# A change to a kernel

A Trainium2 kernel in Tile. Each change is traced through the code before it is run; then its result is given, and at the end why.

## The inputs

From the reference program:

~~~python
D_MODEL = 1024
BATCH = 1
SEQ = 512
DEPTH = 1
N_META = 16
BLOCK = 128
WINDOW = 128
ATTN_PAD = BLOCK - N_META
ATTN_WIDTH = D_MODEL // 2
HEAD_DIM = 64
N_Q_HEADS = ATTN_WIDTH // HEAD_DIM
N_KV_HEADS = 2
GQA = N_Q_HEADS // N_KV_HEADS
KV_WIDTH = N_KV_HEADS * HEAD_DIM
SSM_WIDTH = D_MODEL - ATTN_WIDTH
SSM_CH = 16
SSM_GROUPS = SSM_WIDTH // SSM_CH
SSM_STATE = 64
DT_MIN = 0.001
DT_MAX = 0.1
IN_WIDTH = ATTN_WIDTH + 2 * KV_WIDTH + SSM_WIDTH
PEER_HEADS = 8
PEER_N_KEYS = 128
PEER_EXPERTS = PEER_N_KEYS * PEER_N_KEYS
PEER_TOPK = 16
PEER_DK = 256
PEER_HALF = PEER_DK // 2
PEER_CHUNK = 256
NORM_EPS = 1e-6
MASK_VALUE = -1e30
DEPTH_2 = 2
GROUP_WIDTH = 256
MIX_WIDTH = 4 * GROUP_WIDTH
Q_BLOCK = 128
EPS = 1e-6
D_FF = 2816
A_HEADS = 4
A_HEAD_DIM = 64
IDX_HEADS = 8
IDX_DIM = 32
TOPK_MAX = 256
REL_BUCKETS = 32
REL_MAX_DIST = 128
B_HEADS = 4
B_KEY_DIM = 32
B_VAL_DIM = 64
B_GATE_RANK = 16
B_GATE_TAU = 16.0
B_CHUNK = 64
C_CHANNELS = 256
C_KERNEL = 31
D_HEADS = 4
def setup_inputs(seed=0):
    out = dict(first_inputs(seed))
    for name, value in second_inputs(seed + 1).items():
        if name != "x":
            out[name + "_2"] = value
    return out
def setup_inputs(seed=0):
    import zlib
    import numpy as np
    out = dict(_drawn_inputs(seed))
    spreads = {}
    factors = {'q_norm_g': 2.953,
     'attn_sinks': 6.046,
     'ssm_a_re': 8.0,
     'ssm_glu_b': 4.38,
     'attn_out_g': 2.693,
     'a_q_norm_2': 8.0,
     'a_k_norm_2': 8.0,
     'rel_bias_2': 4.38,
     'b_gate_bias_2': 3.465,
     'b_out_norm_2': 4.038,
     'c_dw_b_2': 4.219,
     'c_norm_2': 3.323,
     'd_qa_norm_2': 8.0,
     'd_kva_norm_2': 5.023,
     'd_q_norm_2': 8.0,
     'd_k_norm_2': 8.0,
     'ffn2_norm_2': 2.821}
    for name, (base, spread) in spreads.items():
        noise = np.random.default_rng([zlib.crc32(name.encode()), seed]).standard_normal(out[name].shape)
        drawn = base * np.exp(spread * noise) if base else spread * noise
        out[name] = jnp.asarray(drawn.astype(out[name].dtype))
    for name, factor in factors.items():
        out[name] = (out[name] * factor).astype(out[name].dtype)
    return out
~~~

## The kernel

This version passes the check below. Parts that the changes do not touch are left out, as marked.

~~~python
import math
from contextlib import ExitStack, contextmanager
import numpy as np
import concourse.bass as bass
import concourse.tile as tile
from concourse import mybir
from concourse._compat import with_exitstack
F32 = mybir.dt.float32
F32R = mybir.dt.float32r
I32 = mybir.dt.int32
U32 = mybir.dt.uint32
AF = mybir.ActivationFunctionType
OP = mybir.AluOpType
# ... lines 14 to 16 left out
P = 128
D = 1024
NCH = 8
T = 512
# ... lines 21 to 64 left out
    A = dict(zip(("cst", "cst1"), constants()))
# ... lines 66 to 96 left out
class Net:
    def __init__(self, ctx, tc, A):
        self.tc, self.nc, self.A, self.ctx = tc, tc.nc, A, ctx
# ... lines 100 to 102 left out
        self.dram = ctx.enter_context(tc.tile_pool(name="dram", bufs=1, space=DRAM))
# ... lines 104 to 112 left out
    def c(self, name):
        a, b = CST[name] if name in CST else CST1[name]
        return (self.cst if name in CST else self.cst1)[:, a:b]
# ... lines 116 to 121 left out
    def nm(self, s):
        self.n += 1
        return f"{s}_{self.n}"
    def ps(self, tag=None, label="ps"):
        self.turn += 1
        return self.psum.tile([P, 512], F32, tag=tag or self.ptag or BANKS[self.turn % 4], name=self.nm(label if tag or not self.ptag else self.label))
    @contextmanager
    def banks(self, tag, label, scratch=None):
        old = self.ptag, self.label, self.scratch
        self.ptag, self.label, self.scratch = tag, label, scratch
        yield
        self.ptag, self.label, self.scratch = old
# ... lines 134 to 137 left out
    def split(self, src, hi, lo):
        self.nc.scalar.activation(hi, src, AF.Copy)
        self.nc.vector.tensor_tensor(lo, src, hi.bitcast(F32), op=OP.subtract)
    def load_w(self, pool, dram_ap, n, tag, bufs=2, q=None, sub=None):
# ... lines 142 to 159 left out
    def tok_rstd(self, pool, ssq, n, scale=1.0):
        nc = self.nc
        V = nc.vector
# ... lines 163 to 167 left out
        nc.scalar.activation(r, r, AF.Exp, scale=-0.5)
# ... lines 169 to 174 left out
        ps = self.ps()
# ... lines 176 to 188 left out
class Block1:
    def __init__(self, net, hT):
        self.net, self.nc, self.tc, self.A, self.hT = net, net.nc, net.tc, net.A, hT
    def run(self):
        net, nc = self.net, self.nc
# ... lines 194 to 215 left out
    def lw(self, dram, sub=None):
        net, nc, w = self.net, self.nc, self.w
        raw, hi, lo = (w.tile([P, 512], dt, tag=t, name=net.nm(t), bufs=3)
                       for t, dt in (("wr", F32), ("wh", F32R), ("wl", F32R)))
        nc.sync.dma_start(raw, dram)
        nc.scalar.activation(hi, raw, AF.Copy)
        (sub or nc.vector).tensor_tensor(lo, raw, hi.bitcast(F32), op=OP.subtract)
        return [a.rearrange("p (c m) -> p c m", c=4) for a in (hi, lo)]
    def load_x(self):
        net, nc, w = self.net, self.nc, self.w
        V = nc.vector
# ... lines 227 to 243 left out
        net, nc, w, m = self.net, self.nc, self.w, self.m
        ss, sm = net.ps("pd", "ssx"), net.ps("pd", "ssm")[:, :NM]
# ... lines 246 to 253 left out
        for o, n, ps in ((0, NM, sm), (NM, T, ss)):
# ... lines 255 to 257 left out
    def params(self):
        net, nc, p = self.net, self.nc, self.e
        V, G = nc.vector, nc.gpsimd
# ... lines 261 to 264 left out
        self.sd = p.tile([P, 32, 16], F32, name="sd")
# ... lines 266 to 276 left out
        def exp(d, x):
# ... lines 278 to 293 left out
        V.tensor_scalar(ph, th, 0.5, None, op0=OP.mult)
# ... lines 295 to 300 left out
        V.scalar_tensor_tensor(sn, n1, 1.0, ph, op0=OP.add, op1=OP.mult)
        horner(z, [(-1.0) ** i / math.factorial(2 * i) for i in range(1, 8)], cs)
        V.tensor_scalar(cs, cs, 1.0, None, op0=OP.add)
        V.tensor_mul(cs, cs, sn)
        V.tensor_scalar(cs, cs, 2.0, None, op0=OP.mult)
# ... lines 306 to 367 left out
        V, un, t, cmul, pair = self.nc.vector, self.un, self.ut, self.cmul, self.pair
# ... lines 369 to 381 left out
        for dst, src in ((q, u), (u, q), ([ph8[:, 0, :, 0], ph8[:, 1, :, 0]], u)):
# ... lines 383 to 394 left out
    def proj(self, b, tag, n):
        net = self.net
        ws = [self.lw(self.A["w1"][b, k], self.nc.gpsimd if k and b < 2 else None) for k in range(2)]
        out = [(o, m, net.ps(tag, "proj")[:, :m]) for o, m in (((0, 264), (264, 264)) if n == 528 else ((NM, T),))]
# ... lines 399 to 405 left out
    def inputs(self):
        net, nc, p = self.net, self.nc, self.p
        self.U = p.tile([P, 32, NB], F32, name="U")
        ud = net.dram.tile([512, 8 * NB], F32, name="ud")
        src = ud.rearrange("(g c) (s b) -> s c g b", c=16, s=8)
# ... lines 411 to 424 left out
    def maps(self):
        net, nc, p = self.net, self.nc, self.p
        V, G = nc.vector, nc.gpsimd
        ident = net.c("ident")
        self.QT = self.big("QT")[:, :4096].rearrange("p (g k) -> p g k", g=32)
        kps = self.kps = net.ps("pd", "km")
# ... lines 431 to 457 left out
    def kernel_map(self):
        net, nc, p = self.net, self.nc, self.p
        V, G = nc.vector, nc.gpsimd
# ... lines 461 to 463 left out
        V.tensor_tensor(kmf, kmf, self.kps, op=OP.add)
# ... lines 465 to 468 left out
    def states(self):
        net, nc, w = self.net, self.nc, self.w
        V, G = nc.vector, nc.gpsimd
# ... lines 472 to 504 left out
    def outputs(self):
        net, nc, p = self.net, self.nc, self.p
        GT = self.big("GT")[:, :4096].rearrange("p (g t c) -> p g t c", g=32, t=8)
        for k in range(4):
            src, d = self.G0.rearrange("p t (g c) -> p t g c", c=16)[:, :, k * 8:k * 8 + 8], GT[:, k * 8:k * 8 + 8]
# ... lines 510 to 530 left out
    def qkv(self):
        net, nc, p, w = self.net, self.nc, self.p, self.w
        V, G = nc.vector, nc.gpsimd
# ... lines 534 to 536 left out
        for o, m, ps in self.proj(8, "pa", 528):
# ... lines 538 to 564 left out
        for o, m, ps in self.proj(9, "pa", 528):
            V.tensor_tensor(v[:, o:o + m], ps, self.r[:, o:o + m], op=OP.mult)
        self.vt = p.tile([P, 5, P], F32, name="vt")
        ps = net.ps("pb", "vt")
        for i in range(4):
            nc.tensor.transpose(ps[:, i * P:(i + 1) * P], v[:, NM + i * P:NM + (i + 1) * P], net.c("ident"))
        nc.scalar.activation(self.vt[:, 1:].rearrange("p i m -> p (i m)"), ps, AF.Copy)
        ps = net.ps("pb", "vm")
        nc.tensor.transpose(ps[:NM, :P], v[:, :NM], net.c("ident"))
        nc.scalar.activation(self.vt[:NM, 0], ps[:NM, :P], AF.Copy)
# ... lines 575 to 578 left out
    def attention(self):
        net, nc, p, w = self.net, self.nc, self.p, self.w
        V = nc.vector
        band, ident = net.c("band"), net.c("ident")
        self.oT = self.qT
        for n in range(4):
            k0 = 0 if n else P
            qs = slice(n * P, (n + 1) * P)
            po = None
            for h in range(2):
                sm = self.e.tile([P, 4, 272], F32, tag="sm", name=net.nm("sm"), bufs=4)
                for c in range(4):
                    ps = net.ps("pa", "sc")
# ... lines 592 to 601 left out
                for c in range(4):
                    nc.scalar.activation(sm[:, c, k0:], sm[:, c, k0:], AF.Exp, bias=st[:, 0, c:c + 1],
# ... lines 604 to 610 left out
                for o, m, _ in keys:
                    tp = net.ps("pb", "tp")
                    for c in range(4):
                        nc.tensor.transpose(tp[:m, c * P:(c + 1) * P], sm[:, c, o:o + m], ident)
                    pt = self.e.tile([P, T], F32, tag="pt", name=net.nm("pt"), bufs=3)
                    nc.scalar.activation(pt[:m], tp[:m], AF.Copy)
                    pts.append(pt)
                po = po or net.ps("pd", "po")
                for k, (o, m, tile_) in enumerate(keys):
                    nc.tensor.matmul(po[h * 64:h * 64 + 64], self.vt[:m, tile_, h * 64:h * 64 + 64], pts[k][:m],
                                     start=k == 0, stop=k == len(keys) - 1)
            nc.scalar.activation(self.oT[:, :, qs], po.rearrange("p (c t) -> p c t", c=4), AF.Copy)
    def rows_rstd(self, x, n):
        net, nc, w = self.net, self.nc, self.w
        acc = None
        for xc in x:
            sq = net.sc(w)
            nc.scalar.activation(sq, xc, AF.Square)
            if acc is not None:
                nc.gpsimd.tensor_tensor(sq, acc, sq, op=OP.add)
            acc = sq
        ps = net.ps()
        nc.tensor.matmul(ps, net.c("ones"), acc, start=True, stop=True)
        r = self.e.tile([P, T], F32, tag="rr", name=net.nm("rr"))
        nc.scalar.activation(r, ps, AF.Ln, bias=net.epsc, scale=1.0 / n)
        nc.scalar.activation(r, r, AF.Exp, scale=-0.5)
        return r
    def gained(self, x, g, t):
        nc = self.nc
        hi, lo = (t[:, k * 2048:(k + 1) * 2048].rearrange("p (c t) -> p c t", c=4) for k in range(2))
        for c in range(4):
            gc = g[:, c:c + 1]
            nc.scalar.activation(hi[:, c], x[:, c], AF.Identity, scale=gc)
            nc.vector.scalar_tensor_tensor(lo[:, c], x[:, c], gc, hi[:, c].bitcast(F32), op0=OP.mult, op1=OP.subtract)
        return hi, lo
    def glu(self, z):
        net, nc = self.net, self.nc
        t = self.big("zh", F32R)
        zh, zl = (t[:, k * 2048:(k + 1) * 2048].rearrange("p (c t) -> p c t", c=4) for k in range(2))
        for c in range(4):
            nc.scalar.activation(zh[:, c], z[:, c], AF.Copy)
            nc.gpsimd.tensor_tensor(zl[:, c], z[:, c], zh[:, c].bitcast(F32), op=OP.subtract)
        sg = []
        for m in range(4):
            wh, wl = self.lw(self.A["wglu"][m])
# ... lines 656 to 658 left out
            sg.append(net.sc(self.w))
            self.tc.keep_in_program_order(nc.scalar.activation(sg[m], ps, AF.Sigmoid, bias=net.v("glub", m)))
        self.exp_set()
        for m in range(4):
            nc.vector.tensor_mul(z[:, m], z[:, m], sg[m])
        with net.banks("pc", "ssz"):
            return self.rows_rstd([z[:, m] for m in range(4)], 512)
    def out(self, z, rz):
        net, nc, hT = self.net, self.nc, self.hT
        V = nc.vector
        with net.banks("pd", "sso"):
# ... lines 670 to 674 left out
        for k, (h, l, r) in enumerate(((oh, ol, ro), (zh, zl, rz))):
            for m in range(NCH):
                wh, wl = self.lw(self.A["wo1"][k, m], nc.gpsimd if m % 2 else None)
                ps = net.ps(("pa", "pb")[m % 2] if not k else None, "wo")
                for c in range(4):
                    net.mm3(ps, (wh[:, c], wl[:, c]), (h[:, c], l[:, c]), c == 0, c == 3)
                t = net.sc(self.w)
                V.tensor_tensor(t, ps, r, op=OP.mult)
                x = hT[:, m]
                if k:
                    x, t = x.rearrange("p (b s) -> p b s", s=8), tok(t)
                (V if m % 2 or k else nc.gpsimd).tensor_tensor(x, x, t, op=OP.add)
W_OFF = np.cumsum([0, 256, 256, 256, 256, 32, 8, 128, 128, 256, 16, 256, 512, 256, 128, 32])
(AQ, AK, AV, IQ, IK, IW, BQ, BK, BV, BG, BR, CU, DCQ, DCKV, DKPE, _END) = W_OFF
F_CH = 22
# ... lines 690 to 696 stand in the diff
    L = 2
    A["f_gu"] = np.stack([np.stack([np.concatenate([wblocks(x[f"ffn{i}_gate_2"][l]), wblocks(x[f"ffn{i}_up_2"][l])], -1)
                                    for i in (1, 2)]) for l in range(L)])
    A["f_dn"] = np.stack([np.stack([np.concatenate(
        [b for a, e in F_GRP for b in wblocks(x[f"ffn{i}_down_2"][l][a * P:e * P])], 1)
        for i in (1, 2)]) for l in range(L)])
    wi, wo, uq, ukv, dw, gu = [], [], [], [], [], []
    vec2 = np.zeros((L, P, VEC2_W), np.float32)
    for l in range(L):
        w = x["w_in_2"][l]
        pe = w[:, DKPE:DKPE + 32]
        ik = w[:, IK:IK + 32]
        z = np.zeros((D, 48), np.float32)
        wi.append(wblocks(np.concatenate(
            [w[:, IQ:IQ + 256], ik, ik, ik, ik, w[:, BG:BG + 16], z[:, :16],
# ... lines 712 to 714 left out
        wo.append(wblocks(np.concatenate([x["w_out_2"][l][c * P:(c + 1) * P] for c in YORD], 0)))
        u = x["d_uq_2"][l].reshape(256, 4, 96)
        uq.append(wblocks(np.concatenate([u, u[:, :, 64:][:, :, SWAP]], 2).reshape(256, 512)).transpose(1, 0, 2)
                  .reshape(P, -1))
        kv = x["d_ukv_2"][l].reshape(128, 4, 128)
        ukv.append(np.concatenate([kv[:, :, :64].reshape(128, 256), kv[:, :, 64:].reshape(128, 256)], 1))
        dw.append(fm(x["c_dw_w_2"][l][:, 0].T).reshape(P, -1))
        gu.append(x["b_gate_up_2"][l])
# ... lines 723 to 725 left out
        v = {
# ... lines 727 to 729 left out
            "cb": cols(x["c_dw_b_2"][l]), "cn": cols(x["c_norm_2"][l]),
# ... lines 731 to 737 left out
    for n, a in (("w2", wi), ("wo2", wo), ("uq", uq), ("ukv", ukv), ("dw", dw),
                 ("gup", gu)):
        A[n] = np.stack(a)
# ... lines 741 to 745 left out
for _n, _w in (("f1", 8), ("f2", 8), ("mix", 8), ("aq", 1), ("ak", 1), ("bgb", 1), ("bon", 1), ("cb", 2), ("cn", 2),
# ... lines 747 to 749 left out
def constants2():
# ... lines 751 to 753 left out
    ang = np.arange(T, dtype=np.float32)[:, None] * freqs[None, :].astype(np.float32)
    cos, sin = np.cos(ang).astype(np.float32).T, np.sin(ang).astype(np.float32).T
    rope = np.ones((P, T), np.float32)
# ... lines 757 to 770 left out
class Block2:
    def __init__(self, net, ctx):
        self.net, self.nc, self.tc, self.A = net, net.nc, net.tc, net.A
# ... lines 774 to 776 left out
        self.rope = self.p.tile([P, T], F32, name="rope")
# ... lines 778 to 788 left out
        for i in range(2):
            self.qb.append(self.p.tile([P, 4, P], F32, name=f"qb{i}"))
            nc.gpsimd.memset(self.qb[i], 0.0)
        self.rel_bias()
    def rel_bias(self):
        net, nc, w = self.net, self.nc, self.w
        n = 383
        oh = self.mt("ds")[:32, :n]
# ... lines 797 to 801 left out
        self.bias = self.p.tile([P, 4, 256], F32, name="bias")
        for h in range(4):
            lt = self.mt("gl")[:32, :P]
# ... lines 805 to 807 left out
            row = self.mt("ml")[:, :n]
            nc.scalar.activation(row, ps, AF.Copy)
            nc.sync.dma_start(rows[:, h], row)
        skew = flat[127:127 + P * (4 * n - 1)].rearrange("(t r) -> t r", t=P)
        for h in range(4):
            nc.sync.dma_start(self.bias[:, h], skew[:, h * n:h * n + 256])
    def mt(self, tag, dt=F32):
        return self.p.tile([P, T], dt, tag=tag, name=self.net.nm(tag), bufs=TAGS[tag])
    def mts(self, tag, n, dt=F32R):
        return [self.mt(tag, dt) for _ in range(n)]
    def gv(self, name, i=None):
        a, b = VEC2[name]
        return self.vec[:, a:b] if i is None else self.vec[:, a + i:a + i + 1]
    def layer(self, l, x):
        net, nc = self.net, self.nc
# ... lines 823 to 827 left out
    def scaled(self, x, g):
        nc = self.nc
        xh, xl = self.mts("x", NCH), self.mts("x", NCH)
        for c in range(NCH):
            gc = self.gv(g, c)
            nc.scalar.activation(xh[c], x[:, c], AF.Identity, scale=gc)
            nc.vector.scalar_tensor_tensor(xl[c], x[:, c], gc, xh[c].bitcast(F32), op0=OP.mult, op1=OP.subtract)
        return xh, xl, self.rows_rstd([x[:, c] for c in range(NCH)], D)
    def rows_rstd(self, x, n):
        net, nc, w = self.net, self.nc, self.w
        acc = None
        for c, xc in enumerate(x):
            sq = net.sc(w)
            nc.scalar.activation(sq, xc, AF.Square)
            if acc is not None:
                nc.gpsimd.tensor_tensor(sq, acc, sq, op=OP.add)
            acc = sq
        ps = net.ps()
        nc.tensor.matmul(ps, net.c("ones"), acc, start=True, stop=True)
        r = self.mt("rs")
        self.exp_set()
        nc.scalar.activation(r, ps, AF.Ln, bias=net.epsc, scale=1.0 / n)
        nc.scalar.activation(r, r, AF.Exp, scale=-0.5)
        return r
    def lw(self, dram, n, eng=None, tag=None):
        net, nc, w = self.net, self.nc, self.w
        raw = w.tile([P, 1024], F32, tag="wr", name=net.nm("wr"), bufs=2)[:, :n]
        if tag:
            hi, lo = self.mt(tag, F32R), self.mt(tag, F32R)
        else:
            hi = w.tile([P, 1024], F32R, tag="wh", name=net.nm("wh"), bufs=2)[:, :n]
            lo = w.tile([P, 1024], F32R, tag="wl", name=net.nm("wl"), bufs=2)[:, :n]
        nc.sync.dma_start(raw if len(dram.shape) == 2 else raw.rearrange("p (m k) -> p m k", m=dram.shape[1]), dram)
        nc.scalar.activation(hi, raw, AF.Copy)
        (eng or nc.vector).tensor_tensor(lo, raw, hi.bitcast(F32), op=OP.subtract)
        return hi, lo
    def ffn(self, l, i, x):
        net, nc = self.net, self.nc
        V = nc.vector
        def gu(f, k):
            return [t.rearrange("p (c m) -> p c m", c=NCH) for t in self.lw(
                self.A["f_gu"][l, i, f][:, k * 1024:(k + 1) * 1024], 1024)]
        first = [gu(0, k) for k in range(2)]
        xh, xl, r = self.scaled(x, f"f{i + 1}")
        for a, e in F_GRP:
            hh, hl = [], []
            for f in range(a, e):
                ps = []
                for k in range(2):
                    wh, wl = gu(f, k) if f else first[k]
                    ps.append(net.ps())
# ... lines 879 to 885 left out
                hh.append(self.mt("ml", F32R))
                hl.append(self.mt(("ds", "gl")[f % 2], F32R))
                net.split(u, hh[-1], hl[-1])
            for m in range(NCH):
                n = (e - a) * P
                o = a * D + m * n
                wh, wl = (t.rearrange("p (c m) -> p c m", c=e - a) for t in self.lw(self.A["f_dn"][l, i][:, o:o + n], n))
                ps = net.ps()
                for c in range(e - a):
                    net.mm3(ps, (wh[:, c], wl[:, c]), (hh[c], hl[c]), c == 0, c == e - a - 1)
                V.scalar_tensor_tensor(x[:, m], ps, 0.5, x[:, m], op0=OP.mult, op1=OP.add)
# ... lines 897 to 907 stand in the diff
            return ps
        def keep(b, tag):
            t = self.mt(tag)
            V.tensor_mul(t, proj(b), rx)
            return t
        def rsc():
            return self.mt("r")
        def glsc():
            return self.mt("gl")
        v = {}
        vt = p.tile([P, 4, 512], F32, tag="vt", name=net.nm("vt"))
        yh, yl = [None] * NCH, [None] * NCH
        def values(b):
            t = keep(19 + b, "rg")
            ps = net.ps("pc", "vtr")
            for i in range(4):
                nc.tensor.transpose(ps[:, i * P:(i + 1) * P], t[:, i * P:(i + 1) * P], net.c("ident"))
            nc.scalar.activation(vt[:, :, b * P:(b + 1) * P], ps.rearrange("p (i m) -> p i m", i=4), AF.Copy)
        def index():
            with net.banks("pc", "index", rsc):
                v["masks"] = self.index(v["iq"], v["ik"], v["t3"])
        def mla_in():
            with net.banks("pb", "mlain"):
                v["mla"] = self.mla_in(l, v["lat"], v["t3"])
        def gla_in():
            with net.banks("pd", "gla", glsc):
                v["glain"] = self.gla_in(l, *v["bqk"], v["t3"])
        def gla():
            with net.banks("pd", "gla", glsc):
# ... lines 937 to 948 stand in the diff
        def silu():
            for t in v["rg"] + v["acc"]:
                self.tc.keep_in_program_order(nc.scalar.activation(t, t, AF.Silu))
            self.exp_set()
        def ysplit(c):
            for m in range(2):
                k = c + m
                yh[k], yl[k] = self.mt("x", F32R), self.mt("x", F32R)
                if c == 4:
                    src = v["acc"][m]
                elif c == 2:
# ... lines 960 to 966 stand in the diff
                if yh[c] is None:
                    yh[c], yl[c] = self.mt("x", F32R), self.mt("x", F32R)
# ... lines 969 to 975 stand in the diff
            "ik": lambda: v.update(ik=keep(2, "ds")),
            "index": index,
            "lat": lambda: v.update(lat=[keep(b, "ml") for b in (10, 11, 12)]),
# ... lines 979 to 985 stand in the diff
            "rg": lambda: v.update(rg=[keep(17, "rg"), keep(18, "rg")]),
            "conv_norm": conv_norm,
            "silu": silu,
        }
        for j in range(4):
            steps[f"v{j}"] = lambda j=j: values(j)
            steps[f"mla{j}"] = lambda j=j: mla(j)
            steps[f"dsa{j}"] = lambda j=j: dsa(j)
            steps[f"topk{j}"] = lambda j=j: self.topk(v["masks"][j])
        for c in (2, 4, 6):
            steps[f"y{c}"] = lambda c=c: ysplit(c)
        for s in ORDER:
            steps[s]()
        for a, e, g in WOP:
            for m0 in range(0, NCH, g):
                wh, wl = (t.rearrange("p (m c k) -> p m c k", m=g, k=P) for t in self.lw(
                    self.A["wo2"][l, m0:m0 + g, :, a * P:e * P].rearrange("m p k -> p m k"), g * (e - a) * P, nc.vector if a else nc.gpsimd))
                for m in range(m0, m0 + g):
                    ps = net.ps(("pa", "pd")[m % 2], "wo")
# ... lines 1005 to 1008 left out
    def softmax_pv(self, sm, n, vof, dst):
        net, nc, w = self.net, self.nc, self.w
        V = nc.vector
# ... lines 1012 to 1015 left out
        for h in range(4):
            nc.scalar.activation(sm[h][:, :n], sm[h][:, :n], AF.Exp, bias=st[:, 0, h:h + 1],
                                 accum_out=st[:, 1, h:h + 1])
        V.reciprocal(st[:, 2], st[:, 1])
        ident = net.c("ident")
        for c in range(2):
            pts = []
            for h in (2 * c, 2 * c + 1):
                (V.tensor_scalar(sm[h][:, :n], sm[h][:, :n], st[:, 2, h:h + 1], None, op0=OP.mult) if h % 2 else nc.scalar.activation(sm[h][:, :n], sm[h][:, :n], AF.Identity, scale=st[:, 2, h:h + 1]))
                tp = net.ps()
                for k in range(n // P):
                    nc.tensor.transpose(tp[:, k * P:(k + 1) * P], sm[h][:, k * P:(k + 1) * P], ident)
                pt = w.tile([P, T], F32, tag="pt", name=net.nm("pt"), bufs=2)
                nc.scalar.activation(pt[:, :n], tp[:, :n], AF.Copy)
                pts.append(pt)
            po = net.ps()
            for h in (2 * c, 2 * c + 1):
                for k in range(n // P):
                    nc.tensor.matmul(po[(h % 2) * 64:(h % 2) * 64 + 64, :P], vof(k, h),
                                     pts[h % 2][:, k * P:(k + 1) * P], start=k == 0, stop=k == n // P - 1)
            dst(c, po[:, :P])
# ... lines 1037 to 1043 stand in the diff
        nc.scalar.activation(iw, ps[:, :32].rearrange("p (i h) -> p i h", i=4), AF.Copy, scale=8 ** -0.5)
        masks = [self.caus, None, None, None]
        for j in (3, 2, 1):
            n = (j + 1) * P
            ts = slice(j * P, n)
            acc = self.mt("ds")[:, :n]
            for h in range(8):
                qb = self.qb[h // 4]
                if h % 4 == 0:
                    for k in range(4):
                        hs = slice(k * 32, k * 32 + 32)
                        nc.scalar.activation(qb[hs, k], iq[h // 4][hs, ts], AF.Copy)
                ps = net.ps()
                nc.tensor.matmul(ps[:, :n], qb[:, h % 4], ik[:, :n], start=True, stop=True)
                r = net.sc(w)
                nc.scalar.activation(r[:, :n], ps[:, :n], AF.Relu, scale=32 ** -0.5)
                wc = iw[:, j, h:h + 1]
                if h == 0:
                    V.tensor_scalar(acc, r[:, :n], wc, None, op0=OP.mult)
                else:
                    V.scalar_tensor_tensor(acc, r[:, :n], wc, acc, op0=OP.mult, op1=OP.add)
            V.tensor_add(acc[:, ts], acc[:, ts], self.caus)
            masks[j] = acc
        return masks
    def topk(self, acc):
        V = self.nc.vector
        m8 = self.w.tile([P, 8], F32, tag="m8", name=self.net.nm("m8"))
        for _ in range(16):
            V.max(m8, acc)
            V.match_replace(acc, m8, acc, -3e38)
        V.tensor_scalar(acc, acc, -2e38, NEG, op0=OP.is_gt, op1=OP.mult)
    def qk_norm(self, qk):
        net, nc, w = self.net, self.nc, self.w
        V = nc.vector
        ps = net.ps()
        bo = net.c("bo64")[:, 0:P:64]
        for k, t in enumerate(qk):
# ... lines 1081 to 1089 left out
        V.tensor_mul(g, self.gv("aq"), self.gv("ak"))
        for m in range(2):
            rb = net.sc(w)
            nc.scalar.activation(rb.rearrange("p (i h d) -> p i h d", i=4, h=2),
                                 r[:, 16:].rearrange("p (i h) -> p i h", i=4)[:, :, 2 * m:2 * m + 2].unsqueeze(3)
                                 .to_broadcast([P, 4, 2, 64]), AF.Copy)
            ps = net.ps()
            for i in range(4):
                nc.tensor.transpose(ps[:, i * P:(i + 1) * P], rb[:, i * P:(i + 1) * P], net.c("ident"))
            V.scalar_tensor_tensor(qk[2 + m], qk[2 + m], g, ps, op0=OP.mult, op1=OP.mult)
        return rq
    def dsa(self, j, mask, qk, rq, vt, yh, yl, tag):
        net, nc, w, p = self.net, self.nc, self.w, self.p
        V = nc.vector
        n = (j + 1) * P
        ts = slice(j * P, n)
        sm = self.mts(tag, 4, F32)
        o = max(0, n - 256)
        bo = 256 - (n - o)
        for h in range(4):
            V.tensor_tensor(sm[h][:, o:n], self.bias[:, h, bo:], mask[:, o:n], op=OP.add)
# ... lines 1111 to 1114 left out
            nc.tensor.matmul(ps[:, :n], qk[h // 2][hs, ts], qk[2 + h // 2][hs, :n], start=True, stop=True)
            V.scalar_tensor_tensor(sm[h][:, :n], ps[:, :n], rq[:, j, h:h + 1], sm[h][:, :n], op0=OP.mult, op1=OP.add)
        self.softmax_pv(sm, n, lambda k, h: vt[:, k, h * 64:(h + 1) * 64],
                        lambda c, po: net.split(po, yh[c][:, ts], yl[c][:, ts]))
    def exp_set(self):
        self.tc.keep_in_program_order(self.nc.scalar.preload_act_table_set("natural_log_exp_and_others"))
    def mla_in(self, l, lats, t3):
        net, nc, w = self.net, self.nc, self.w
        V = nc.vector
        lat = []
        for raw, g in ((lats[:2], "qa"), (lats[2:], "kva")):
            h = self.mts("ml", len(raw))
            lo = self.mts("ml", len(raw))
            net.norm_fm(w, raw, self.gv(g), 128 * len(raw), T, h, lo)
            lat.append((h, lo))
        (qh, ql), (kh, kl) = lat
        ones = net.c("ones")
        kr = self.mt("ml")
        rt = net.sc(w)
        V.scalar_tensor_tensor(kr[64:96], t3[64:96], self.gv("dk")[64:96], self.rope[64:96], op0=OP.mult, op1=OP.mult)
        V.scalar_tensor_tensor(rt[64:96], t3[96:128], self.gv("dk")[96:128], self.rope[96:128], op0=OP.mult,
# ... lines 1136 to 1138 left out
        for o in (0, 512):
            wuq.append(self.lw(self.A["uq"][l][:, o:o + 512], 512, nc.gpsimd, "sm"))
        wkv = self.lw(self.A["ukv"][l], 512, nc.gpsimd, "sd")
        ident = net.c("ident")
# ... lines 1143 to 1145 left out
        nc.scalar.activation(sqp[64:96], t3[64:96], AF.Square)
        for i in range(4):
            ts = slice(i * P, (i + 1) * P)
            ps = net.ps()
            net.mm3(ps, (kh[0][:, ts], kl[0][:, ts]), wkv, True, True)
            t = self.mt("ml")
            nc.scalar.activation(t, ps, AF.Copy)
            kv.append(t)
# ... lines 1154 to 1156 left out
        ps = net.ps()
        for i in range(4):
            nc.tensor.matmul(ps[:, i:i + 1], sqp[64:96, i * P:(i + 1) * P], ones[64:96, 0:1], start=True, stop=True)
            nc.tensor.transpose(ps[:, 32 + i * 32:64 + i * 32], kr[64:96, i * P:(i + 1) * P], ident[64:96, 64:96])
        krt = w.tile([P, 132], F32, tag="krt", name=net.nm("krt"), bufs=1)
        nc.scalar.activation(krt[:, :128], ps[:, 32:160], AF.Copy)
        nc.scalar.activation(krt[:, 128:], ps[:, :4], AF.Copy)
# ... lines 1164 to 1166 left out
        for i in range(4):
            f = self.mt("sd")[:, :384].rearrange("p (h d) -> p h d", h=4)
# ... lines 1169 to 1172 left out
            kf.append(f)
        Q, K = [], []
        psq = net.ps("pd", "mlaq")
        for h in range(4):
# ... lines 1177 to 1182 left out
            t = self.mt("ml")
            V.scalar_tensor_tensor(t[:96], ps[:96], self.gv("dq")[:96], self.rope[:96], op0=OP.mult, op1=OP.mult)
            rt = net.sc(w)
            V.scalar_tensor_tensor(rt[64:96], ps[96:128], self.gv("dq")[96:128], self.rope[96:128], op0=OP.mult,
# ... lines 1187 to 1191 left out
            Q.append(t)
        rq = w.tile([P, 4, 4], F32, tag="rqd", name=net.nm("rqd"), bufs=1)
        V.tensor_copy(rq.rearrange("p a b -> p (a b)"), net.tok_rstd(w, psq[:, :16], 96, 96 ** -0.5))
        for h in range(4):
            ps = net.ps()
            for i in range(4):
                nc.tensor.transpose(ps[:96, i * P:(i + 1) * P], kf[i][:, h], ident)
            t = self.mt("ml")
            nc.scalar.activation(t[:96], ps[:96], AF.Identity, scale=self.gv("dk1")[:96])
            K.append(t)
        return Q, K, kv, rq
    def mla(self, j, qkv, ya):
        net, nc = self.net, self.nc
        V = nc.vector
        Q, K, kv, rq = qkv
        n = (j + 1) * P
        ts = slice(j * P, n)
        sm = self.mts("sm", 4, F32)
        for h in range(4):
            ps = net.ps()
            nc.tensor.matmul(ps[:, :n], Q[h][:96, ts], K[h][:96, :n], start=True, stop=True)
            r = rq[:, j, h:h + 1]
            if j:
# ... lines 1215 to 1221 stand in the diff
        gu = w.tile([16, P], F32, tag="gu", name=net.nm("gu"), bufs=1)
        nc.scalar.dma_start(gu, self.A["gup"][l])
        ps = net.ps()
        nc.tensor.matmul(ps, gu, t3[:16], start=True, stop=True)
        ga, e = self.mt("gl"), self.mt("gl")
        V.tensor_scalar(ga, ps, self.gv("bgb"), None, op0=OP.add)
        nc.scalar.activation(e, ga, AF.Abs)
        nc.scalar.activation(e, e, AF.Exp, scale=-1.0)
        nc.scalar.activation(e, e, AF.Ln, bias=self.one)
        V.scalar_tensor_tensor(ga, ga, 0.0, e, op0=OP.min, op1=OP.subtract)
        V.tensor_scalar(ga, ga, 1.0 / 16.0, None, op0=OP.mult)
        b = self.mt("gl")
        b3 = b.rearrange("p (c t) -> p c t", c=8)
        rs = net.sc(w)
        nc.scalar.activation(rs.rearrange("p (c t) -> p c t", c=8), self.rs.unsqueeze(1).to_broadcast([P, 8, 64]),
                             AF.Copy)
        V.tensor_tensor_scan(b, rs, ga, 0.0, op0=OP.mult, op1=OP.add)
# ... lines 1239 to 1244 left out
        kd = self.mt("gl")
# ... lines 1246 to 1250 left out
        for i in range(4):
            nc.tensor.transpose(tp[:, i * P:(i + 1) * P], kd[:, i * P:(i + 1) * P], net.c("ident"))
        kt = self.mt("gl")
        nc.scalar.activation(kt, tp, AF.Copy)
        qe = self.mt("gl")
        qe4 = qe.rearrange("p (c i t) -> p c i t", c=8, i=4)
        V.tensor_tensor(qe4, b4, ref.unsqueeze(3).to_broadcast([P, 8, 4, 16]), op=OP.subtract)
        nc.scalar.activation(qe, qe, AF.Exp)
        qs = 32 ** -0.5
        qi = self.mt("gl")
        nc.scalar.activation(qi, b, AF.Exp)
        V.scalar_tensor_tensor(qi, qi, qs, bq, op0=OP.mult, op1=OP.mult)
        ke = []
        for s in range(4):
            k = self.mt("gl")
# ... lines 1266 to 1270 left out
            ke.append(k)
        return b3, kt, dl, qe, qi, ke
    def gla(self, parts, bq, bk, vt):
        net, nc, w, p = self.net, self.nc, self.w, self.p
        V = nc.vector
# ... lines 1276 to 1289 left out
        for i in range(4):
            ts = slice(i * P, (i + 1) * P)
            qb = self.qb[i % 2]
            for h in range(4):
                hs = slice(h * 32, h * 32 + 32)
                V.scalar_tensor_tensor(qb[hs, h], qe[hs, ts], qs, bq[hs, ts], op0=OP.mult, op1=OP.mult)
            pa = net.ps()
            for s in range(4):
                q, d = (t.rearrange("p h (c s t) -> p h c s t", c=2, s=4)[:, :, :, s] for t in (
                    qb, pa.rearrange("p (h q) -> p h q", h=4)))
                nc.tensor.matmul(d, ke[s][:, ts], q, start=True, stop=True)
            a = self.mt("gl")
            V.tensor_tensor(a.rearrange("p (h t) -> p h t", h=4), pa.rearrange("p (h t) -> p h t", h=4),
                            self.gm.unsqueeze(1).to_broadcast([P, 4, P]), op=OP.mult)
            at.append(a)
        out = []
        for m in range(2):
            po = net.ps()
            pr = slice(m * 64, m * 64 + 64)
            for i in range(4):
                for h in (2 * m, 2 * m + 1):
                    rows = slice((h % 2) * 64, (h % 2) * 64 + 64)
                    nc.tensor.matmul(po[rows, i * P:(i + 1) * P], vt[:, i, 256 + h * 64:256 + (h + 1) * 64],
                                     at[i][:, h * P:(h + 1) * P], start=True, stop=False)
                for c in (2 * i, 2 * i + 1):
                    nc.tensor.matmul(po[:, c * 64:(c + 1) * 64], S[pr, c], qi[pr, c * 64:(c + 1) * 64],
                                     start=False, stop=c % 2 == 1)
            r = net.rstd(w, net.sumsq(w, [po], net.c("bo64"), T), 64, T)
            o = self.mt("gl")
# ... lines 1319 to 1347 stand in the diff
        for m in range(2):
            self.nc.vector.scalar_tensor_tensor(acc[m], acc[m], self.gv("cn", m), r, op0=OP.mult, op1=OP.mult)
SEGS = ((0, 1, 16), (1, 2, 8), (2, 4, 5), (4, 8, 3), (8, 16, 1))
NC_ = sum((a1 - a0) * nb for a0, a1, nb in SEGS)
NGT = 128
ND = T - NGT
NG4 = ND // 32
AHEAD = 34
LAST = 6
BIGS = 36
# ... lines 1358 to 1365 left out
class Peer:
    def __init__(self, net, hT):
        self.net, self.nc, self.tc, self.A, self.hT = net, net.nc, net.tc, net.A, hT
    def run(self):
        net, nc, tc = self.net, self.nc, self.tc
# ... lines 1371 to 1387 left out
    def norm(self):
        net, p, w, hT = self.net, self.p, self.w, self.hT
        self.xh = p.tile([P, NCH, T], F32R, name="pxh")
        self.xl = p.tile([P, NCH, T], F32R, name="pxl")
        net.norm_fm(w, [hT[:, c] for c in range(NCH)], net.v("norm2"), D, T, [self.xh[:, c] for c in range(NCH)],
                    [self.xl[:, c] for c in range(NCH)])
    def route(self):
        net, nc, p, w = self.net, self.nc, self.p, self.w
        V, G = nc.vector, nc.gpsimd
# ... lines 1397 to 1399 left out
        def queries(h):
# ... lines 1401 to 1403 left out
            for s in range(2):
                wh, wl = (a.rearrange("p (c m) -> p c m", c=NCH) for a in
                          net.load_w(w, self.A["wq"][2 * h + s], 1024, "w", sub=V if h < 1 else G))
                with net.banks("pb", "q"):
# ... lines 1408 to 1410 left out
                q = w.tile([P, T], F32, tag="q", name=net.nm("q"), bufs=2)
                nc.scalar.activation(q, ps, AF.Copy)
                with net.banks("pc", "sc"):
# ... lines 1414 to 1418 left out
                nc.scalar.activation(sm.rearrange("p a b -> p (a b)"), ps, AF.Copy)
                out.append(sm)
            return out
        def top_sums(h, sms):
            E = V if h >= 6 or h <= 1 else G
# ... lines 1424 to 1433 left out
            for dst, src in ((cand, v), (num, xf)):
                o = 0
                for a0, a1, nb in SEGS:
                    n = a1 - a0
                    E.tensor_tensor(dst[:, :, o:o + n * nb].rearrange("p t (a b) -> p t a b", a=n),
                                    src[:, :, 0, a0:a1].unsqueeze(3).to_broadcast([P, 4, n, nb]),
                                    src[:, :, 1, :nb].unsqueeze(2).to_broadcast([P, 4, n, nb]), op=OP.add)
# ... lines 1441 to 1449 left out
        def numbers(h, cf, num):
            ohs = []
            for i in (0, 2):
                oh = w.tile([P, 2, 16, NC_], F32, tag="roh", name=net.nm("roh"))
                V.tensor_tensor(oh, cf[:, i:i + 2].unsqueeze(3).to_broadcast([P, 2, 16, NC_]), iota, op=OP.is_equal)
                (G if h < 5 else V).tensor_tensor(oh, oh, num[:, i:i + 2].unsqueeze(2).to_broadcast([P, 2, 16, NC_]), op=OP.mult)
                ohs.append(oh)
            return ohs
        qs, ts, ohs = [queries(0)], None, None
        for h in range(10):
            if h < 7:
                qs.append(queries(h + 1))
            if ts:
                cf = pick(h - 1, ts[0])
                ohs = numbers(h - 1, cf, ts[1])
            ts = top_sums(h, qs[h]) if h < 8 else None
# ... lines 1466 to 1470 left out
        V = self.nc.vector
# ... lines 1472 to 1476 left out
    def gates(self):
        net, nc, p, w = self.net, self.nc, self.p, self.w
        V = nc.vector
        ident, iota = net.c("ident"), net.c("iota")
# ... lines 1481 to 1532 left out
        net, nc, p = self.net, self.nc, self.p
# ... lines 1534 to 1548 left out
        net, nc, w = self.net, self.nc, self.w
# ... lines 1550 to 1560 left out
    def experts(self):
        net, nc, w, hT = self.net, self.nc, self.w, self.hT
        V = nc.vector
        if NGT:
            self.gather_setup()
        out = [[net.ps(BANKS[1 + i], "V") for _ in range(2)] for i in range(ND // P)]
        done, got = AHEAD, 0
        slots = NGT
        for b in range(P):
# ... lines 1570 to 1579 left out
            for i, ps in enumerate(out):
                ts = slice(i * P, (i + 1) * P)
# ... lines 1582 to 1591 left out
        ident = net.c("ident")
        for i, ps in enumerate(out):
# ... lines 1594 to 1603 left out
    def gather_setup(self):
        net, nc, w = self.net, self.nc, self.w
        V = nc.vector
        ident = net.c("ident")
# ... lines 1608 to 1632 left out
        self.acc = w.tile([P, D], F32, tag="acc", name="acc", bufs=1)
# ... lines 1634 to 1636 left out
        net, nc, w = self.net, self.nc, self.w
        V = nc.vector
# ... lines 1639 to 1652 left out
    def gather_end(self):
        net, nc, hT = self.net, self.nc, self.hT
        ident = net.c("ident")
# ... lines 1656 to 1666 left out
def net_kernel(ctx, tc, A, out):
    net = Net(ctx, tc, A)
    hp = ctx.enter_context(tc.tile_pool(name="hT", bufs=1))
# ... lines 1670 to 1682 left out
    A = layout(x)
# ... lines 1684 to 1698 left out
~~~

## The check

Each version is built for the chip and then run in the instruction-level simulator with its race detector on. The run must end, and the outputs must be finite and agree with the reference within bounds. A version can fail by a data race, a semaphore race, a deadlock, NaN or inf, wrong values, a read of memory that it has not written, or a refusal by the build. The simulator fills memory that was never written with NaN and refuses most reads of bytes that still belong to an earlier tile. Tile gives a tile its slot at its first write; tiles of one tag take their slots in the order in which the code first writes them, while other ready work may be reordered; a deadlock over slots is found when the kernel is built.

## Change 1, to the kernel above

~~~diff
--- before.py
+++ after.py
@@ -690,7 +690,7 @@
 TAGS = {"x": 16, "ml": 12, "ds": 7, "sm": 4, "sd": 4, "gl": 10, "r": 2, "t3": 1, "rg": 2, "cv": 2, "rs": 1}
 F_GRP = ((0, 8), (8, 15), (15, 22))
 SWAP = np.r_[16:32, 0:16]
-ORDER = "hp ik t3 iq exp index lat mla_in conv bqk v3 gla_in v2 v0 gla mla0 v1 mla1 mla3 qk mla2 qkn conv_norm topk2 rg silu topk1 y4 y2 topk3 y6 dsa0 dsa3 dsa1 dsa2".split()
+ORDER = "hp ik t3 iq exp index lat mla_in conv bqk v3 gla_in v2 v0 gla mla0 v1 mla1 mla3 qk mla2 conv0 qkn conv_norm topk2 rg silu topk1 y4 y2 topk3 y6 dsa0 dsa3 dsa1 dsa2".split()
 WOP = ((0, 4, 2), (4, 8, 2))
 YORD = (4, 5, 2, 3, 6, 7, 0, 1)
 def layout2(x, A):
@@ -897,11 +897,11 @@
     def mixer(self, l, x):
         net, nc, w, p = self.net, self.nc, self.w, self.p
         V = nc.vector
-        first = {b: self.lw(self.A["w2"][l, b], 1024) for b in (13, 15)}
+        first = {b: self.lw(self.A["w2"][l, b], 1024) for b in (14, 16)}
         xh, xl, rx = self.scaled(x, "mix")
         def proj(b):
             wh, wl = (a.rearrange("p (c m) -> p c m", c=NCH)
-                      for a in first.pop(b, None) or self.lw(self.A["w2"][l, b], 1024, nc.vector if b in (14, 16) else nc.gpsimd))
+                      for a in first.pop(b, None) or self.lw(self.A["w2"][l, b], 1024, nc.vector if b in (13, 15) else nc.gpsimd))
             ps = net.ps("pa", "win")
             for c in range(NCH):
                 net.mm3(ps, (wh[:, c], wl[:, c]), (xh[c], xl[c]), c == 0, c == NCH - 1)
@@ -937,12 +937,19 @@
                 v["gla"] = self.gla(v["glain"], *v["bqk"], vt)
         def mla(j):
             if "ya" not in v:
-                v["ya"] = p.tile([P, 2, T + 30], F32, tag="hp", name=net.nm("ya"))[:, :, :T]
+                v["ya"] = [p.tile([P, T + 30], F32, tag="hp1", name=net.nm("ya"))[:, :T], p.tile([P, T], F32, tag="ya", name=net.nm("ya"))]
             with net.banks("pb", "mla"):
                 self.mla(j, v["mla"], v["ya"])
         def qkn():
             with net.banks("pc", "qkn", rsc):
                 v["rq"] = self.qk_norm(v["qk"])
+        def conv():
+            h0, h1, dw = v["hp"]
+            v["acc"] = [None, self.conv1(h1, dw)]
+        def conv0():
+            h0, h1, dw = v["hp"]
+            with net.banks("pd", "conv"):
+                v["acc"][0] = self.conv0(h0, dw)
         def conv_norm():
             with net.banks("pd", "convn", rsc):
                 self.conv_norm(v["acc"])
@@ -960,7 +967,7 @@
                     src = v["gla"][m]
                     V.tensor_mul(src, src, v["rg"][m])
                 else:
-                    src = v["ya"][:, m]
+                    src = v["ya"][m]
                 net.split(src, yh[k], yl[k])
         def dsa(j):
             for c in range(2):
@@ -969,7 +976,7 @@
             with net.banks(("pb", "pc")[j % 2], "dsa"):
                 self.dsa(j, v["masks"][j], v["qk"], v["rq"], vt, yh, yl, ("sm", "sd")[j % 2])
         steps = {
-            "hp": lambda: v.update(hp=self.conv_in(proj, rx)),
+            "hp": lambda: v.update(hp=self.conv_in(l, proj, rx)),
             "exp": self.exp_set,
             "t3": lambda: v.update(t3=keep(3, "t3")),
             "iq": lambda: v.update(iq=[keep(0, "ds"), keep(1, "ds")]),
@@ -979,7 +986,8 @@
             "mla_in": mla_in,
             "bqk": lambda: v.update(bqk=[keep(8, "gl"), keep(9, "gl")]),
             "gla_in": gla_in,
-            "conv": lambda: v.update(acc=self.conv(l, v["hp"])),
+            "conv": conv,
+            "conv0": conv0,
             "qk": lambda: v.update(qk=[keep(b, "ds") for b in (4, 5, 6, 7)]),
             "qkn": qkn,
             "gla": gla,
@@ -1037,7 +1045,7 @@
     def index(self, iq, ik, t3):
         net, nc, w, p = self.net, self.nc, self.w, self.p
         V = nc.vector
-        iw = w.tile([P, 4, 8], F32, tag="iw", name=net.nm("iw"))
+        iw = w.tile([P, 4, 8], F32, tag="iw", name=net.nm("iw"), bufs=1)
         ps = net.ps()
         for i in range(4):
             nc.tensor.transpose(ps[:, i * 8:(i + 1) * 8], t3[32:40, i * P:(i + 1) * P], net.c("ident")[32:40, 32:40])
@@ -1215,7 +1223,7 @@
                 nc.scalar.activation(sm[h][:, :j * P], ps[:, :j * P], AF.Identity, scale=r)
             V.scalar_tensor_tensor(sm[h][:, ts], ps[:, ts], r, self.caus, op0=OP.mult, op1=OP.add)
         self.softmax_pv(sm, n, lambda k, h: kv[k][:, 256 + h * 64:256 + (h + 1) * 64],
-                        lambda c, po: nc.scalar.activation(ya[:, c, ts], po, AF.Copy))
+                        lambda c, po: nc.scalar.activation(ya[c][:, ts], po, AF.Copy))
     def gla_in(self, l, bq, bk, t3):
         net, nc, w, p = self.net, self.nc, self.w, self.p
         V = nc.vector
@@ -1319,29 +1327,40 @@
             V.scalar_tensor_tensor(o, po, self.gv("bon"), r, op0=OP.mult, op1=OP.mult)
             out.append(o)
         return out
-    def conv_in(self, proj, rx):
+    def conv_in(self, l, proj, rx):
         net, nc, w, p = self.net, self.nc, self.w, self.p
-        hp = p.tile([P, 2, T + 30], F32, tag="hp", name=net.nm("hp"))
-        nc.gpsimd.memset(hp[:, :, :30], 0.0)
-        for m in range(2):
+        dw = w.tile([P, 2, 31], F32, tag="dw", name=net.nm("dw"), bufs=1)
+        nc.scalar.dma_start(dw.rearrange("p a b -> p (a b)"), self.A["dw"][l])
+        hp = []
+        for m in (1, 0):
+            h = p.tile([P, T + 30], F32, tag=f"hp{m}", name=net.nm("hp"))
+            nc.gpsimd.memset(h[:, :30], 0.0)
             pa, pg = proj(13 + m), proj(15 + m)
             sg = net.sc(w)
-            nc.vector.tensor_mul(hp[:, m, 30:], pa, rx)
+            nc.vector.tensor_mul(h[:, 30:], pa, rx)
             nc.vector.tensor_mul(sg, pg, rx)
             nc.scalar.activation(sg, sg, AF.Sigmoid)
-            nc.vector.tensor_mul(hp[:, m, 30:], hp[:, m, 30:], sg)
-        return hp
-    def conv(self, l, hp):
-        net, nc, w = self.net, self.nc, self.w
-        V = nc.vector
-        dw = w.tile([P, 2, 31], F32, tag="dw", name=net.nm("dw"), bufs=1)
-        nc.scalar.dma_start(dw.rearrange("p a b -> p (a b)"), self.A["dw"][l])
-        acc = self.mts("cv", 2, F32)
-        for m, a in enumerate(acc):
-            V.tensor_scalar(a, hp[:, m, 0:T], dw[:, m, 0:1], self.gv("cb", m), op0=OP.mult, op1=OP.add)
-            for k in range(1, 31):
-                V.scalar_tensor_tensor(a, hp[:, m, k:k + T], dw[:, m, k:k + 1], a, op0=OP.mult, op1=OP.add)
-        return acc
+            nc.vector.tensor_mul(h[:, 30:], h[:, 30:], sg)
+            hp.append(h)
+        return hp[1], hp[0], dw
+    def conv1(self, hp, dw):
+        G = self.nc.gpsimd
+        t, a = self.mts("cv", 2, F32)
+        G.tensor_scalar(a, hp[:, 0:T], dw[:, 1, 0:1], self.gv("cb", 1), op0=OP.mult, op1=OP.add)
+        for k in range(1, 31):
+            G.tensor_scalar(t, hp[:, k:k + T], dw[:, 1, k:k + 1], None, op0=OP.mult)
+            G.tensor_tensor(a, a, t, op=OP.add)
+        return a
+    def conv0(self, hp, dw):
+        net, nc = self.net, self.nc
+        ps = net.ps()
+        dg = self.mt("sd").rearrange("p (a k) -> p a k", a=4)
+        for k in range(31):
+            nc.scalar.activation(dg[:, k % 4], net.c("ident"), AF.Identity, scale=dw[:, 0, k:k + 1])
+            nc.tensor.matmul(ps, dg[:, k % 4], hp[:, k:k + T], start=k == 0, stop=k == 30)
+        a = self.mt("cv")
+        nc.scalar.activation(a, ps, AF.Identity, bias=self.gv("cb", 0))
+        return a
     def conv_norm(self, acc):
         net, w = self.net, self.w
         r = net.rstd(w, net.sumsq(w, acc, net.c("ones"), T), 256, T)
~~~

### Trace

1. Hunks in diff order.
 - `ORDER`: inserts `conv0` between `mla2` and `qkn`.
 - `first`: preloads blocks 14 and 16 instead of 13 and 15. The vector-engine choice in `proj` moves to 13 and 15. Tags `wr`, `wh`, `wl`.
 - `mla`: `ya` becomes two tiles, tag `hp1` [P,542] and tag `ya` [P,512].
 - New step functions `conv` and `conv0`, the latter on PSUM tag `pd`.
 - `ysplit`: `v["ya"][m]`.
 - `steps`: `conv_in(l, ...)`, `conv`, `conv0`.
 - `iw` gets `bufs=1`.
 - `self.mla`: destination `ya[c][:, ts]`.
 - `conv_in`: loads `dw`, makes tiles `hp1` then `hp0`. `conv1` runs on GpSimd with two `cv` tiles. `conv0` runs on ScalarE and TensorE with one `sd` tile, one `pd` bank and one `cv` tile.

2. Preloads. `first` holds 14 and 16, and the loop `for m in (1, 0)` calls `proj(14)`, `proj(16)`, then `proj(13)`, `proj(15)`. The first two pop from `first`, so both `wh`/`wl` slots are consumed by the first trip before the second trip's `lw` needs them. If the loop had stayed at (0, 1), `proj(13)` would have wanted a third slot while two were unread. The reversed loop avoids that.

3. Naming of the halves. Trip m=1 appends to `hp` first, so `hp[0]` is half 1 and `hp[1]` half 0. `return hp[1], hp[0], dw` gives (half 0, half 1, dw), and both step functions unpack `h0, h1, dw`. `conv1(h1)` uses `dw[:, 1, ...]` with `gv("cb", 1)`, and `conv0(h0)` uses `dw[:, 0, ...]` with `gv("cb", 0)`. The pairing holds.

4. Written bytes of `hp`. `memset(h[:, :30])` and `tensor_mul(h[:, 30:], pa, rx)` cover all 542 columns. Reads are `k:k+T`: k=0 reads 0..511, k=15 reads 15..526, k=30 reads 30..541. Nothing lies outside or unwritten.

5. `conv1` arithmetic. First trip: a = hp[0:512]·dw0 + cb. Then t = hp[k:]·dwk and a = a + t for k=1..30. That is the old 31-tap sum. GpSimd operands are all SBUF (`hp`, `dw`, `vec`, `cv`), so the ban on GpSimd touching PSUM is not met. Could the eight cores see stale data between consecutive instructions? The Trainium skill's GPSIMD page warns only where a core reads partitions that a different core wrote. Here every operand keeps its partition, and Tile adds waits besides. `t` is rewritten at k+1 after being read at k, a same-tile dependency that Tile records.

6. Is `G.tensor_scalar` with two [P,1] operands legal? Both are fp32, one of shape [P,1] from `dw` and one from `gv`, so their dtypes agree. The printed lines show nothing against it. The form `scalar_tensor_tensor` is not put on GpSimd.

7. `conv0` arithmetic. `dg[:, k % 4]` = ident scaled per partition by dw[p,0,k]. The matmul gives sum over q of dg[q,p]·hp[q,k+t] = dw[p,k]·hp[p,k+t]. k=0 has `start`, 1..29 neither flag, 30 has `stop`. All 31 matmuls write all 512 columns of one bank, the legal width for one matmul, with a 128-column F32 stationary. The bias is added on evacuation, before `cn` and `rstd`. Operands are plain F32, like the existing `matmul(ps, net.c("ones"), acc)`, so no reduced precision enters.

8. Reuse of `dg`. Trip k=4 writes block 0, which matmul k=0 reads. This is a write after read within one tile, and Tile tracks that access history. Trip k=30 writes block 2, last read at k=26, likewise ordered.

9. Could `sd` (4 slots) deadlock? Earlier writers in code order: `wkv` two tiles, `kf` four tiles. The last readers of `kf` are the transposes that fill `K` inside `mla_in`, before `conv0`. `dg` therefore finds a slot, and `dsa3` (four `sd` tiles) takes its fourth slot after `dg`'s last matmul. No reader of an earlier tile waits on `dg`, apart from ordinary progress.

10. `cv` (2 slots). First writes in code order: `a` of `conv1`, `t`, then `a` of `conv0`. The third waits for `t` to be released, after the k=30 add on GpSimd. That chain needs only `hp1`, `dw` and `vec`, nothing that follows `conv0`. While it waits, `conv0` holds one `pd` bank. The next `pd` user in code is `conv_norm`, which needs `conv0` anyway. The two survivors are released after `y4`, before the next layer's `conv1` writes. Closed by `G.tensor_tensor(a, a, t, op=OP.add)` being t's last reader.

11. `hp1` shared with `ya[0]`. If its pool has one slot, as the old `hp`/`ya` sharing implies, the first write of `ya[0]` in `mla0` waits for `conv1`'s last read. `conv` precedes `mla0` in `ORDER` and depends on no `mla` step. `ya[0]`'s last read is `y6`, and the next layer's memset of `hp1` comes later in code. The pool line is left out. `hp0` is read by `conv0` after the `mla` steps, and it has its own tag, so `ya` need not wait for that read; the split exists for that.

12. `ya` reads. `mla0..3` write columns 0..511 of both tiles through `ya[c][:, ts]`, and `y6` reads `v["ya"][0]` and `[1]`, both [P,512], after all four. Does any old `[:, c, ts]` indexing survive in print? The two printed uses are both changed.

13. `acc` list. `conv` sets `[None, a1]`; `conv0` fills index 0; `conv_norm`, `silu`, `y4` follow in `ORDER`. No reader sees None.

14. `dw` now lives from `hp` to `conv0` in its single slot. The next layer's DMA comes after in code and waits for the release. `iw` at one slot is written once per layer and read only in `index`, so it is safe.

15. Activation tables. `Identity` counts among the cheap fillers that the skill's ScalarE page puts in every set, so the added ACTIVATEs fit under the exp set and near `silu`.

16. Space. `hp` was 2·542·4 = 4336 bytes; now 2168 + 2168 + 2048 = 6384, so +2048 bytes per partition, less the `iw` slots saved at 128 bytes each. The pool lines are left out and no total can be formed. Growth is small, though trimming `iw` hints at a tight budget.

17. Weighing. No fault is established. The riskiest new access is the third `cv` tile taking `t`'s slot together with `ya[0]` taking `hp1`. Both close by code order and Tile's release tracking. The remaining doubts are the uncounted 2 KiB and the GpSimd `tensor_scalar` form. The forecast is a pass.

Verdict before the run: it passes the check (chance of passing: 81 in 100).

### Result

The version passed the check.

## Why change 1 passed

A near version was refused by the build:

~~~text
ValueError: I-19483: Engine Pool is invalid for TensorScalarPtr instruction. Must be DVE. A scalar_tensor_tensor runs only on the Vector engine (DVE), and the compiler refuses the program. Use nc.vector.scalar_tensor_tensor
  line 826, in layer: self.mixer(l, x)
  line 1001, in mixer: steps[s]()
  line 948, in conv: v["acc"] = self.conv(l, v["hp"])
  line 1352, in conv: nc.gpsimd.scalar_tensor_tensor(a, hp[:, 1, k:k + T], dw[:, 1, k:k + 1], a, op0=OP.mult, op1=OP.add)
~~~

From that version to this one (the hunks that bear on the fault; 6 others are left out):

~~~diff
--- before.py
+++ after.py
@@ -691,5 +691,5 @@
 F_GRP = ((0, 8), (8, 15), (15, 22))
 SWAP = np.r_[16:32, 0:16]
-ORDER = "hp ik t3 iq exp index lat mla_in bqk v3 gla_in v2 v0 gla mla0 v1 mla1 mla3 qk mla2 conv qkn conv_norm topk2 rg silu topk1 y4 y2 topk3 y6 dsa0 dsa3 dsa1 dsa2".split()
+ORDER = "hp ik t3 iq exp index lat mla_in conv bqk v3 gla_in v2 v0 gla mla0 v1 mla1 mla3 qk mla2 conv0 qkn conv_norm topk2 rg silu topk1 y4 y2 topk3 y6 dsa0 dsa3 dsa1 dsa2".split()
 WOP = ((0, 4, 2), (4, 8, 2))
 YORD = (4, 5, 2, 3, 6, 7, 0, 1)
@@ -938,5 +938,5 @@
         def mla(j):
             if "ya" not in v:
-                v["ya"] = p.tile([P, 2, T], F32, tag="ya", name=net.nm("ya"))
+                v["ya"] = [p.tile([P, T + 30], F32, tag="hp1", name=net.nm("ya"))[:, :T], p.tile([P, T], F32, tag="ya", name=net.nm("ya"))]
             with net.banks("pb", "mla"):
                 self.mla(j, v["mla"], v["ya"])
@@ -945,6 +945,10 @@
                 v["rq"] = self.qk_norm(v["qk"])
         def conv():
+            h0, h1, dw = v["hp"]
+            v["acc"] = [None, self.conv1(h1, dw)]
+        def conv0():
+            h0, h1, dw = v["hp"]
             with net.banks("pd", "conv"):
-                v["acc"] = self.conv(l, v["hp"])
+                v["acc"][0] = self.conv0(h0, dw)
         def conv_norm():
             with net.banks("pd", "convn", rsc):
@@ -1323,33 +1328,38 @@
             out.append(o)
         return out
-    def conv_in(self, proj, rx):
+    def conv_in(self, l, proj, rx):
         net, nc, w, p = self.net, self.nc, self.w, self.p
-        hp = p.tile([P, 2, T + 30], F32, tag="hp", name=net.nm("hp"))
-        nc.gpsimd.memset(hp[:, :, :30], 0.0)
-        for m in range(2):
+        dw = w.tile([P, 2, 31], F32, tag="dw", name=net.nm("dw"), bufs=1)
+        nc.scalar.dma_start(dw.rearrange("p a b -> p (a b)"), self.A["dw"][l])
+        hp = []
+        for m in (1, 0):
+            h = p.tile([P, T + 30], F32, tag=f"hp{m}", name=net.nm("hp"))
+            nc.gpsimd.memset(h[:, :30], 0.0)
             pa, pg = proj(13 + m), proj(15 + m)
             sg = net.sc(w)
-            nc.vector.tensor_mul(hp[:, m, 30:], pa, rx)
+            nc.vector.tensor_mul(h[:, 30:], pa, rx)
             nc.vector.tensor_mul(sg, pg, rx)
             nc.scalar.activation(sg, sg, AF.Sigmoid)
-            nc.vector.tensor_mul(hp[:, m, 30:], hp[:, m, 30:], sg)
-        return hp
-    def conv(self, l, hp):
-        net, nc, w = self.net, self.nc, self.w
-        V = nc.vector
-        dw = w.tile([P, 2, 31], F32, tag="dw", name=net.nm("dw"), bufs=1)
-        nc.scalar.dma_start(dw.rearrange("p a b -> p (a b)"), self.A["dw"][l])
-        acc = self.mts("cv", 2, F32)
+            nc.vector.tensor_mul(h[:, 30:], h[:, 30:], sg)
+            hp.append(h)
+        return hp[1], hp[0], dw
+    def conv1(self, hp, dw):
+        G = self.nc.gpsimd
+        t, a = self.mts("cv", 2, F32)
+        G.tensor_scalar(a, hp[:, 0:T], dw[:, 1, 0:1], self.gv("cb", 1), op0=OP.mult, op1=OP.add)
+        for k in range(1, 31):
+            G.tensor_scalar(t, hp[:, k:k + T], dw[:, 1, k:k + 1], None, op0=OP.mult)
+            G.tensor_tensor(a, a, t, op=OP.add)
+        return a
+    def conv0(self, hp, dw):
+        net, nc = self.net, self.nc
         ps = net.ps()
+        dg = self.mt("sd").rearrange("p (a k) -> p a k", a=4)
         for k in range(31):
-            dg = w.tile([P, P], F32, tag="dg", name=net.nm("dg"), bufs=4)
-            nc.scalar.activation(dg, net.c("ident"), AF.Identity, scale=dw[:, 0, k:k + 1])
-            nc.tensor.matmul(ps, dg, hp[:, 0, k:k + T], start=k == 0, stop=k == 30)
-        nc.scalar.activation(acc[0], ps, AF.Identity, bias=self.gv("cb", 0))
-        a = acc[1]
-        nc.gpsimd.tensor_scalar(a, hp[:, 1, 0:T], dw[:, 1, 0:1], self.gv("cb", 1), op0=OP.mult, op1=OP.add)
-        for k in range(1, 31):
-            nc.gpsimd.scalar_tensor_tensor(a, hp[:, 1, k:k + T], dw[:, 1, k:k + 1], a, op0=OP.mult, op1=OP.add)
-        return acc
+            nc.scalar.activation(dg[:, k % 4], net.c("ident"), AF.Identity, scale=dw[:, 0, k:k + 1])
+            nc.tensor.matmul(ps, dg[:, k % 4], hp[:, k:k + T], start=k == 0, stop=k == 30)
+        a = self.mt("cv")
+        nc.scalar.activation(a, ps, AF.Identity, bias=self.gv("cb", 0))
+        return a
     def conv_norm(self, acc):
         net, w = self.net, self.w
~~~

The place most easily broken is the move of half 1's 31 taps to GpSimd. The near version issued `nc.gpsimd.scalar_tensor_tensor(a, hp[:, 1, k:k + T], dw[:, 1, k:k + 1], a, op0=OP.mult, op1=OP.add)`, and the build stopped there: "Engine Pool is invalid for TensorScalarPtr instruction. Must be DVE." The rule comes from the message: a `scalar_tensor_tensor` runs only on the Vector engine.

This version splits each tap after the first into `G.tensor_scalar(t, hp[:, k:k + T], dw[:, 1, k:k + 1], None, op0=OP.mult)` and `G.tensor_tensor(a, a, t, op=OP.add)`. The build took both forms. The near version's first tap was already a `nc.gpsimd.tensor_scalar` with two [P, 1] operands, and the refusal names only the later line.

The split needs a second buffer, `t, a = self.mts("cv", 2, F32)`, which takes both `cv` slots. `conv0`'s `a = self.mt("cv")` therefore takes over `t`'s slot once the add for k=30 has read it, a chain that needs nothing after `conv0`. `conv` also moved ahead of `mla0`, so `ya[0]` can follow half 1 under tag `hp1`, while half 0 stays under `hp0` until `conv0` reads it.

On a chip. No chip run of this version is shown, and a pass in the simulator leaves that open.

The trace in hindsight. The forecast was right. Steps 5 and 6 decided it: step 6 notes that `scalar_tensor_tensor` "is not put on GpSimd", the form the near version was refused for, though it gives no rule.

Step 2 holds: with the loop left at (0, 1), `bufs=2` and both slots held unread by 14 and 16, `proj(13)` would need a third slot that only later code frees; that order was not run.

Steps 11 and 16 rested on left-out pool lines. The pass settles the space doubt of step 16 (2,048 bytes added, recounted) and the `tensor_scalar` form of step 6 for the build.

To carry over. When a fused multiply-add moves from the Vector engine to GpSimd, check that the build allows that instruction there; if it is split in two, check where the extra buffer's slot comes from and who takes it next.
